# A change to a kernel

A Trainium2 kernel in raw Bass for eight cores. Each change is traced through the code before it is run; then its result is given, and at the end why.

## The inputs

From the reference program:

~~~python
D_MODEL = 1024
BATCH = 8
SEQ = 2048
DEPTH = 2
DEC_BATCH = 128
DEC_SEQ = 8
PAST_LEN = 16384
N_META = 16
D_CONV = D_MODEL
CONV_W = 31
D_POOL = D_MODEL
POOL_WINDOWS = (2, 4, 8, 16)
N_POOL_GROUPS = len(POOL_WINDOWS)
POOL_GC = D_POOL // N_POOL_GROUPS
POOL_MAX = max(POOL_WINDOWS)
D_FF = ((8 * D_MODEL // 3 + 127) // 128) * 128
FFN_CONV_W = 3
D_IN = 2 * D_CONV + D_POOL + 2 * D_MODEL
EPS = 1e-6
def setup_inputs(seed: int = 0) -> dict:
    key = jax.random.key(seed)
    ks = jax.random.split(key, 24)
    f32 = jnp.float32
    nrm = lambda k, shape, s: (jax.random.normal(k, shape, f32) * s)
    return {
        "x_prompt": nrm(ks[0], (BATCH, SEQ, D_MODEL), 1.0),
        "x_sample": nrm(ks[1], (DEC_BATCH, DEC_SEQ, D_MODEL), 1.0),
        "state_conv": nrm(ks[2], (DEPTH, DEC_BATCH, CONV_W - 1, D_CONV), 0.5),
        "state_pool": nrm(ks[3], (DEPTH, DEC_BATCH, POOL_MAX - 1, D_POOL), 1.0),
        "state_ffn": nrm(ks[4], (DEPTH, DEC_BATCH, FFN_CONV_W - 1, 2 * D_FF), 1.0),
        "meta_tokens": nrm(ks[5], (N_META, D_MODEL), 1.0),
        "norm1_g": 1.0 + nrm(ks[6], (DEPTH, D_MODEL), 0.02),
        "w_in": nrm(ks[7], (DEPTH, D_MODEL, D_IN), D_MODEL ** -0.5),
        "conv_dw": nrm(ks[8], (DEPTH, CONV_W, D_CONV), CONV_W ** -0.5),
        "conv_b": nrm(ks[9], (DEPTH, D_CONV), 0.02),
        "ln_g": 1.0 + nrm(ks[10], (DEPTH, D_CONV), 0.02),
        "ln_b": nrm(ks[11], (DEPTH, D_CONV), 0.02),
        "w_conv_out": nrm(ks[12], (DEPTH, D_CONV, D_MODEL), D_CONV ** -0.5),
        "w_pool": nrm(ks[13], (DEPTH, N_POOL_GROUPS, POOL_GC, POOL_GC), POOL_GC ** -0.5),
        "pool_scale": 1.0 + nrm(ks[14], (DEPTH, D_POOL), 0.02),
        "w_out": nrm(ks[15], (DEPTH, D_MODEL, D_MODEL), D_MODEL ** -0.5),
        "norm2_g": 1.0 + nrm(ks[16], (DEPTH, D_MODEL), 0.02),
        "w_up": nrm(ks[17], (DEPTH, D_MODEL, 2 * D_FF), D_MODEL ** -0.5),
        "ffn_dw": nrm(ks[18], (DEPTH, FFN_CONV_W, 2 * D_FF), FFN_CONV_W ** -0.5),
        "w_down": nrm(ks[19], (DEPTH, D_FF, D_MODEL), D_FF ** -0.5),
        "final_g": 1.0 + nrm(ks[20], (D_MODEL,), 0.02),
    }
~~~

## The kernel

This version passes the check below. Parts that the changes do not touch are left out, as marked.

~~~python
import numpy as np
from contextlib import ExitStack
import concourse.bass as bass
import concourse.mybir as mybir
from concourse.bass_utils import run_bass_kernel_spmd
F32 = mybir.dt.float32
BF16 = mybir.dt.bfloat16
AF = mybir.ActivationFunctionType
ALU = mybir.AluOpType
D = 1024
NCH = 8
SEQ = 2048
NMETA = 16
NSEQ = 16
DSEQ = 8
NS = NSEQ * DSEQ
NTOK = NMETA + SEQ + NS
DEPTH = 2
DFF = 2816
NF = 22
CW = 31
PWIN = (2, 4, 8, 16)
EPS = 1e-6
NSLOT = 6
NRING = 6
MAXT = 1168
V_N1G, V_CB, V_LNG, V_LNB, V_PS, V_N2G, V_FG = 0, 2, 4, 6, 8, 10, 12
NVEC = 13
class Seg:
    def __init__(self, kind, lo, n, pc):
        self.kind, self.lo, self.n, self.pc = kind, lo, n, pc
class Tile:
    def __init__(self, idx, lo, n, segs):
        self.idx, self.lo, self.n, self.segs = idx, lo, n, segs
class Group:
    def __init__(self, idx, p0, pw, has_s):
        self.idx, self.p0, self.pw, self.has_s = idx, p0, pw, has_s
        self.first, self.last = idx == 0, has_s
        self.tg = pw + (NS if has_s else 0)
        self.tiles = [Tile(i, 512 * i, 512, [Seg("P", 512 * i, 512, 0)]) for i in range(pw // 512)]
        lo = 512 * (pw // 512)
        segs = [Seg("P", lo, pw - lo, 0)] if lo < pw else []
        if has_s:
            segs.append(Seg("S", 0, NS, pw - lo))
        if segs:
            self.tiles.append(Tile(len(self.tiles), lo, pw - lo + (NS if has_s else 0), segs))
        self.nt = len(self.tiles)
        self.end = self.nt - 1
GROUPS = [Group(0, 0, 1024, False), Group(1, 1024, 1040, True)]
class Sig:
    def __init__(self, handle, name, old, step=1):
        self.sem, self.name, self.step = handle, name, step
        self.at = old.at if old else {}
        self.known, self.count = bool(old), 0
    def hit(self, key):
        self.count += self.step
        self.at[key] = self.count
        return self.sem
class Engine:
    def __init__(self, eng):
        self.e, self.seen = eng, {}
    def wait_ge(self, sig, key):
        v = sig.at[key] if sig.known else sig.at.get(key, 0)
        if v > self.seen.get(sig.name, 0):
            self.e.wait_ge(sig.sem, v)
            self.seen[sig.name] = v
SIGS = ("const zsq za zg cv zp pc wp gb wco ga wo ls uv ug gc dn "
        "sq sd sga cs zx pb sgb sgc lsq lm2 lsd lz av gx vx gl "
        "rs hn fha sha glu fhz shz lvar lna lu lu2 cso et pbf pm gat xo d31 d3 fhf shf vt1 vt am xd yf gam").split()
class P:
    def __init__(self, old=None):
        self.nc = nc = bass.Bass("TRN2", target_bir_lowering=False)
        self.es = es = ExitStack()
        self.old = old
        di = lambda name, shape: nc.dram_tensor(name, shape, F32, kind="ExternalInput").ap()
        do = lambda name, shape: nc.dram_tensor(name, shape, F32, kind="ExternalOutput").ap()
        a = self.ap = {}
        a["tokens"] = di("tokens", [128, NCH * NTOK])
        a["old_conv"] = di("old_conv", [DEPTH, NSEQ, 22, D])
        a["old_pool"] = di("old_pool", [DEPTH, NSEQ, 7, D])
        a["state_conv"] = di("state_conv", [DEPTH, 128, NCH * NSEQ * 30])
        a["state_pool"] = di("state_pool", [DEPTH, 128, NCH * NSEQ * 15])
        a["state_ffn"] = di("state_ffn", [DEPTH, 128, 2 * NF * 2 * NSEQ])
        a["vectors"] = di("vectors", [128, NCH * NVEC])
        a["conv_dw"] = di("conv_dw", [DEPTH, 128, NCH * CW])
        a["ffn_dw"] = di("ffn_dw", [DEPTH, 128, 2 * NF * 3])
        a["w_in"] = di("w_in", [DEPTH, 20, 128, 2048])
        a["w_conv_out"] = di("w_conv_out", [DEPTH, 4, 128, 2048])
        a["w_pool"] = di("w_pool", [DEPTH, 4, 128, 512])
        a["w_out"] = di("w_out", [DEPTH, 4, 128, 2048])
        a["w_up"] = di("w_up", [DEPTH, 22, 128, 2048])
# ... lines 92 to 101 left out
        sb = lambda name, shape, dt=BF16: es.enter_context(nc.sbuf_tensor(name, shape, dt))
        self.bank = [es.enter_context(nc.psum_tensor(f"bank{i}", [128, 512], F32)) for i in range(8)]
        self.wslot = [sb(f"wslot{i}", [128, 8, 256]) for i in range(NSLOT)]
        self.ident = sb("ident", [128, 128], F32)
        self.identb = sb("identb", [128, 128])
        self.onesD = sb("onesD", [128, 128])
        self.epsc = sb("epsc", [128, 1], F32)
        self.pd = [[sb(f"pd{g}{i}", [128, 128]) for i in range(2)] for g in range(4)]
        self.rr = [sb(f"rr{g}", [128, 16], F32) for g in range(4)]
        self.rm1 = [sb(f"rm1{g}", [128, 16], F32) for g in range(4)]
        self.vecs = sb("vecs", [128, NCH, NVEC], F32)
        self.cw = [sb(f"cw{l}", [128, NCH, CW], F32) for l in range(DEPTH)]
        self.fw = [sb(f"fw{l}", [128, 2 * NF, 3], F32) for l in range(DEPTH)]
        self.hista = [sb(f"hista{l}", [128, NCH, 30]) for l in range(DEPTH)]
        self.histz = [sb(f"histz{l}", [128, NCH, 15]) for l in range(DEPTH)]
        self.histf = [sb(f"histf{l}", [128, 2 * NF, 2]) for l in range(DEPTH)]
        self.sffn = sb("sffn", [128, 2 * NF, 2 * NSEQ])
        self.tailF = sb("tailF", [128, 2 * NF, 2 + 2 * NSEQ], F32)
        self.x = sb("x", [128, NCH, MAXT], F32)
        self.h = sb("h", [128, NCH, MAXT])
        self.sq = [sb(f"sq{i}", [128, 512]) for i in range(3)]
        self.f = [sb(f"f{i}", [128, 512], F32) for i in range(4)]
        with ExitStack() as one:
            self.cs = one.enter_context(nc.sbuf_tensor("cs", [128, NCH, MAXT], BF16))
            self.pm = one.enter_context(nc.sbuf_tensor("pm", [128, NCH, MAXT], BF16))
            self.sconv = one.enter_context(nc.sbuf_tensor("sconv", [128, NCH, NSEQ * 30], BF16))
            self.spool = one.enter_context(nc.sbuf_tensor("spool", [128, NCH, NSEQ * 15], BF16))
        self.act = sb("act", [128, NF, MAXT])
        awid, zwid, fwid = 30 + 1040 + NSEQ * 38, 15 + 1040 + NSEQ * 23, 2 + 1040 + NSEQ * 10
        with ExitStack() as two:
            sbt = lambda name, shape, dt=BF16: two.enter_context(nc.sbuf_tensor(name, shape, dt))
            self.vext = [sbt(f"vext{i}", [128, fwid]) for i in range(2)]
            self.gext = [sbt(f"gext{i}", [128, fwid]) for i in range(2)]
            self.acc = [sbt(f"acc{i}", [128, 512], F32) for i in range(4)]
            self.gl = [sbt(f"gl{i}", [128, 512], F32) for i in range(3)]
            self.d3 = [sbt(f"dg{i}", [128, 3, 128]) for i in range(2)]
        self.zext = [sb(f"zext{i}", [128, zwid]) for i in range(2)]
        self.pbuf = sb("pbuf", [128, 2, MAXT])
        self.sg = [sb(f"sg{i}", [128, 512], F32) for i in range(3)]
        self.lnA = sb("lnA", [128, MAXT], F32)
        self.lnB = sb("lnB", [128, MAXT], F32)
        self.tailA = sb("tailA", [128, NCH, 30 + NS], F32)
        self.tailP = sb("tailP", [128, NCH, 15 + NS], F32)
        self.et = [sb(f"et{i}", [128, 16], F32) for i in range(2)]
        with ExitStack() as three:
            self.aext = [three.enter_context(nc.sbuf_tensor(f"aext{i}", [128, awid], BF16)) for i in range(2)]
            self.d31 = three.enter_context(nc.sbuf_tensor("d31", [128, CW, 128], BF16))
        self.lsg = [sb(f"lsg{i}", [128, 512], F32) for i in range(3)]
        self.lz = [sb(f"lz{i}", [128, 512], F32) for i in range(3)]
        was = old.s if old else {}
        self.s = {n: Sig(es.enter_context(nc.semaphore(f"s_{n}")), n, was.get(n)) for n in SIGS}
        dma = lambda n: Sig(es.enter_context(nc.semaphore(n)), n, was.get(n), 16)
        for n in [f"wload{i}" for i in range(NSLOT)] + ["pin", "xin0", "xin1", "xin2", "yout0", "yout1", "yout2", "stin", "sfin", "mout", "fout", "scopy"]:
            self.s[n] = dma(n)
        self.wload = [self.s[f"wload{i}"] for i in range(NSLOT)]
        self.xin = [self.s[f"xin{i}"] for i in range(3)]
        self.yout = [self.s[f"yout{i}"] for i in range(3)]
        self.pe, self.act_e, self.dve = Engine(nc.tensor), Engine(nc.scalar), Engine(nc.vector)
        self.pool, self.sp = Engine(nc.gpsimd), Engine(nc.sync)
        self.plan = weight_plan(a)
        self.wi = {tag: i for i, (tag, _, _) in enumerate(self.plan)}
        self.bk = old.bk if old else {}
def weight_plan(a):
    plan = []
    for G in GROUPS:
# ... lines 167 to 189 left out
def xcols(G, t):
    lo = NCH * (G.p0 + t.lo)
    return slice(lo, lo + NCH * t.n)
def sview(t, G, H):
    w = H + DSEQ
    return t[:, H + G.pw:H + G.pw + NSEQ * w].rearrange("p (s w) -> p s w", w=w)
def ext(t, G, H, seg, back):
    if seg.kind == "P":
        lo = H + seg.lo - back
        return t[:, lo:lo + seg.n]
    return sview(t, G, H)[:, :, H - back:H - back + DSEQ]
def cols(b, seg):
    v = b[:, seg.pc:seg.pc + seg.n]
    return v if seg.kind == "P" else v.rearrange("p (s t) -> p s t", t=DSEQ)
def tails(G, t, H):
    out = []
    for seg in t.segs if G.last else []:
        if seg.kind == "P":
            lo = max(seg.lo, G.pw - H)
            if seg.lo + seg.n > lo:
                out.append(("P", seg.pc + lo - seg.lo, seg.lo + seg.n - lo, lo - (G.pw - H)))
        else:
            out.append(("S", seg.pc, seg.n, H))
    return out
def ab_hook(G, t):
    return 12 * t + 10
def sum_unit(G, u):
    t, c = divmod(u, 12)
    return (G.tiles[t], c) if 0 <= t < G.nt and c < NCH else None
def apply_hook(G, j):
    return ab_hook(G, G.end) + 2 + j
def pe_program(K):
    nc, pe, S, bk = K.nc, K.pe, K.s, K.bk
    freed = {}
    ring = [0]
    def take(name):
        b = ring[0] % NRING
        ring[0] += 1
        bk[name] = b
        return b
    def norm(kind, G, l):
        for t in G.tiles:
            if (kind, "bank6") in freed or "bank6" in freed:
                pe.wait_ge(*freed["bank6"])
            for c in range(NCH):
                i = (kind, G.idx, l, t.idx, c)
                pe.wait_ge(S["sq"], i)
                nc.tensor.matmul(K.bank[6][:, 0:t.n], lhsT=K.onesD[:, :], rhs=K.sq[sq_slot(K, i)][:, 0:t.n],
                                 start=(c == 0), stop=(c == NCH - 1)).then_inc(S["zsq"].hit(i), 1)
            freed["bank6"] = (S["sd"], (kind, G.idx, l, t.idx))
    def weight(*tag):
        i = K.wi[tag]
        pe.wait_ge(K.wload[i % NSLOT], i)
        return K.wslot[i % NSLOT]
    def dense(b, w, cc, src, t, sig, key, nkc=8):
        for kc in range(nkc):
            ins = nc.tensor.matmul(K.bank[b][:, 0:t.n], lhsT=w[:, kc, 128 * cc:128 * (cc + 1)], rhs=src[:, kc, t.lo:t.lo + t.n],
                                   start=(kc == 0), stop=(kc == nkc - 1))
        ins.then_inc(S[sig].hit(key), 1)
    pe.wait_ge(S["const"], "all")
    for G in GROUPS:
        g = G.idx
        for l in range(DEPTH):
            norm("n1", G, l)
            for q in range(4):
                wa, wg = weight("za", g, l, q), weight("zg", g, l, q)
                for cc in range(2):
                    c = 2 * q + cc
                    for t in G.tiles:
                        i = (g, l, c, t.idx)
                        pe.wait_ge(S["hn"], ("n1", g, l, t.idx, NCH - 1))
                        b = take(("za",) + i)
                        if b in freed:
                            pe.wait_ge(*freed[b])
                        dense(b, wa, cc, K.h, t, "za", i)
                        freed[b] = (S["glu"], i)
                        b = take(("zg",) + i)
                        if b in freed:
                            pe.wait_ge(*freed[b])
                        dense(b, wg, cc, K.h, t, "zg", i)
                        freed[b] = (S["sga"], i)
                    pe.wait_ge(S["d31"], (g, l, c))
                    pe.wait_ge(S["fha"], (g, l, c))
                    ae = K.aext[c % 2]
                    for t in G.tiles:
                        i = (g, l, c, t.idx)
                        b = take(("cv",) + i)
                        if b in freed:
                            pe.wait_ge(*freed[b])
                        pe.wait_ge(S["glu"], i)
                        for seg in t.segs:
                            for k in range(CW):
                                ins = nc.tensor.matmul(cols(K.bank[b], seg), lhsT=K.d31[:, k, :], rhs=ext(ae, G, 30, seg, CW - 1 - k),
                                                       start=(k == 0), stop=(k == CW - 1))
                        ins.then_inc(S["cv"].hit(i), 1)
                        freed[b] = (S["cs"], i)
            hook = [0]
            def ln_sums():
                u = hook[0] - 2
                hook[0] += 1
                if sum_unit(G, u):
                    t, c = sum_unit(G, u)
                    i = (g, l, t.idx, c)
                    if c == 0 and t.idx > 0:
                        pe.wait_ge(S["lna"], (g, l, t.idx - 1))
                    elif c == 0 and "ln" in freed:
                        pe.wait_ge(*freed["ln"])
                        pe.wait_ge(*freed["bank6"])
                    elif c == 0:
                        pe.wait_ge(*freed["bank6"])
                    pe.wait_ge(S["cs"], (g, l, c, t.idx))
                    nc.tensor.matmul(K.bank[6][:, 0:t.n], lhsT=K.onesD[:, :], rhs=K.cs[:, c, t.lo:t.lo + t.n],
                                     start=(c == 0), stop=(c == NCH - 1))
                    pe.wait_ge(S["lsq"], i)
                    nc.tensor.matmul(K.bank[7][:, 0:t.n], lhsT=K.onesD[:, :], rhs=K.sq[sq_slot(K, ("ln",) + i)][:, 0:t.n],
                                     start=(c == 0), stop=(c == NCH - 1)).then_inc(S["ls"].hit(i), 1)
                    if t.idx == G.end and c == NCH - 1:
                        freed["ln"] = freed["bank6"] = (S["lna"], (g, l, t.idx))
            for q in range(4):
# ... lines 309 to 313 left out
                        b = take(("zp",) + i)
                        if b in freed:
                            pe.wait_ge(*freed[b])
                        dense(b, wz, cc, K.h, t, "zp", i)
                        freed[b] = (S["zx"], i)
                        ln_sums()
                for cc in range(2):
                    pe.wait_ge(S["fhz"], (g, l, 2 * q + cc))
                    for t in G.tiles:
                        i = (g, l, 2 * q + cc, t.idx)
                        b = take(("pc",) + i)
                        if b in freed:
                            pe.wait_ge(*freed[b])
                        pe.wait_ge(S["zx"], i)
                        for seg in t.segs:
                            for j in range(win):
                                ins = nc.tensor.matmul(cols(K.bank[b], seg), lhsT=K.pd[q][0 if j == 0 else 1][:, :],
                                                       rhs=ext(K.zext[cc], G, 15, seg, j), start=(j == 0), stop=(j == win - 1))
                        ins.then_inc(S["pc"].hit(i), 1)
                        freed[b] = (S["pbf"], i) if G.first and t.idx == 0 else (S["pb"], i)
                        ln_sums()
                wp, wg = weight("wp", g, l, q), weight("gb", g, l, q)
                for cc in range(2):
                    for t in G.tiles:
# ... lines 338 to 341 left out
                        for c2 in range(2):
                            pe.wait_ge(S["pb"], (g, l, 2 * q + c2, t.idx))
                            if G.first and t.idx == 0:
                                pe.wait_ge(S["pbf"], (g, l, 2 * q + c2, t.idx))
                        dense(b, wp, cc, K.pbuf, t, "wp", i, nkc=2)
                        freed[b] = (S["pm"], i)
# ... lines 348 to 432 left out
def sq_slot(K, key):
    return K.bk.get(("sq", key), 0)
def act_program(K):
    nc, act, S, bk = K.nc, K.act_e, K.s, K.bk
    sqs, sgs, lsgs, accs, gls = [], [], [], [], []
    def square(key, src, n, sig):
        i = len(sqs)
        if i >= 3:
            act.wait_ge(*sqs[i - 3])
        bk[("sq", key)] = i % 3
        nc.scalar.activation(out=K.sq[i % 3][:, 0:n], in_=src, func=AF.Square).then_inc(S[sig].hit(key[1:] if sig == "lsq" else key), 1)
        sqs.append((S["ls"], key[1:]) if sig == "lsq" else (S["zsq"], key))
    def norm(kind, G, l):
        for t in G.tiles:
            for c in range(NCH):
                i = (kind, G.idx, l, t.idx, c)
                if kind == "n1" and l == 0:
                    act.wait_ge(K.xin[t.idx], G.idx)
                elif kind == "n2":
                    act.wait_ge(S["xo"], (G.idx, l, c, t.idx))
                else:
                    act.wait_ge(S["xd"], (G.idx, l - 1 if kind == "n1" else DEPTH - 1, c, t.idx))
                square(i, K.x[:, c, t.lo:t.lo + t.n], t.n, "sq")
            act.wait_ge(S["zsq"], (kind, G.idx, l, t.idx, NCH - 1))
            if sds:
                act.wait_ge(S["rs"], sds[-1])
            i = (kind, G.idx, l, t.idx)
            nc.scalar.activation(out=K.f[0][:, 0:t.n], in_=K.bank[6][:, 0:t.n], func=AF.Sqrt,
                                 bias=K.epsc[:, 0:1]).then_inc(S["sd"].hit(i), 1)
            sds.append(i)
    def sg_take():
        i = len(sgs)
        if i >= 3:
            act.wait_ge(*sgs[i - 3])
        return i % 3
    sds = []
    act.wait_ge(S["const"], "all")
    act.wait_ge(S["pin"], "all")
    for G in GROUPS:
        g = G.idx
        for l in range(DEPTH):
            norm("n1", G, l)
            for c in range(NCH):
                for t in G.tiles:
                    i = (g, l, c, t.idx)
                    act.wait_ge(S["zg"], i)
                    s = sg_take()
                    bk[("sg", "a") + i] = s
                    nc.scalar.activation(out=K.sg[s][:, 0:t.n], in_=K.bank[bk.get(("zg",) + i, 0)][:, 0:t.n],
                                         func=AF.Sigmoid).then_inc(S["sga"].hit(i), 1)
                    sgs.append((S["glu"], i))
                for t in G.tiles:
                    i = (g, l, c, t.idx)
                    act.wait_ge(S["cv"], i)
                    nc.scalar.activation(out=K.cs[:, c, t.lo:t.lo + t.n], in_=K.bank[bk.get(("cv",) + i, 0)][:, 0:t.n], func=AF.Identity,
                                         bias=K.vecs[:, c, V_CB + l:V_CB + l + 1]).then_inc(S["cs"].hit(i), 1)
            hook = [0]
            def ln_work():
                u = hook[0]
                hook[0] += 1
                if sum_unit(G, u):
                    t, c = sum_unit(G, u)
                    act.wait_ge(S["cs"], (g, l, c, t.idx))
                    square(("ln", g, l, t.idx, c), K.cs[:, c, t.lo:t.lo + t.n], t.n, "lsq")
                for t in G.tiles:
                    i = (g, l, t.idx)
                    if u == ab_hook(G, t.idx):
                        act.wait_ge(S["ls"], i + (NCH - 1,))
                        if sds:
                            act.wait_ge(S["rs"], sds[-1])
                        if t.idx > 0:
                            act.wait_ge(S["lna"], (g, l, t.idx - 1))
                        nc.scalar.activation(out=K.f[0][:, 0:t.n], in_=K.bank[6][:, 0:t.n], func=AF.Square).then_inc(S["lm2"].hit(i), 1)
                        act.wait_ge(S["lvar"], i)
                        nc.scalar.activation(out=K.f[0][:, 0:t.n], in_=K.f[1][:, 0:t.n], func=AF.Sqrt,
                                             bias=K.epsc[:, 0:1]).then_inc(S["lsd"].hit(i), 1)
                j = u - apply_hook(G, 0)
                if 0 <= j < NCH * G.nt:
                    ln_apply(j)
            def ln_apply(j):
# ... lines 513 to 524 left out
                nc.scalar.activation(out=K.lz[k % 3][:, 0:t.n], in_=u_[:, 0:t.n], func=AF.Identity, scale=gc,
                                     bias=bc).then_inc(S["lz"].hit(i), 1)
                lsgs.append((S["cso"], i))
            if G.last and l > 0:
                act.wait_ge(S["mout"], ("nps", l - 1))
            for q in range(4):
                for cc in range(2):
                    for t in G.tiles:
# ... lines 533 to 537 left out
                        if q > 0:
                            act.wait_ge(S["pc"], (g, l, c - 2, G.end))
                            if not G.last:
                                act.wait_ge(S["shz"], (g, l, c - 2))
                            if G.first:
                                act.wait_ge(S["pbf"], (g, l, c - 2, 0))
                        for kind, pl, m, tl in tails(G, t, 15):
                            nc.scalar.activation(out=K.tailP[:, c, tl:tl + m], in_=bz[:, pl:pl + m], func=AF.Copy)
                        for seg in t.segs:
                            ins = nc.scalar.activation(out=ext(K.zext[cc], G, 15, seg, 0), in_=cols(bz, seg), func=AF.Copy)
                        ins.then_inc(S["zx"].hit(i), 1)
                for cc in range(2):
                    for t in G.tiles:
                        i = (g, l, 2 * q + cc, t.idx)
                        ln_work()
                        act.wait_ge(S["pc"], i)
                        if q > 0:
                            act.wait_ge(S["wp"], (g, l, 2 * q - 1, t.idx))
                        nc.scalar.activation(out=K.pbuf[:, cc, t.lo:t.lo + t.n], in_=K.bank[bk.get(("pc",) + i, 0)][:, 0:t.n],
                                             func=AF.Copy).then_inc(S["pb"].hit(i), 1)
                for cc in range(2):
                    for t in G.tiles:
# ... lines 560 to 564 left out
                        nc.scalar.activation(out=K.sg[s][:, 0:t.n], in_=K.bank[bk.get(("gb",) + i, 0)][:, 0:t.n],
                                             func=AF.Sigmoid).then_inc(S["sgb"].hit(i), 1)
                        sgs.append((S["pm"], i))
            while hook[0] < apply_hook(G, NCH * G.nt):
# ... lines 569 to 627 left out
def dve_program(K):
    nc, dve, S, bk = K.nc, K.dve, K.s, K.bk
    def norm(kind, G, l, v):
        for t in G.tiles:
            i = (kind, G.idx, l, t.idx)
            dve.wait_ge(S["sd"], i)
            if hns:
                dve.wait_ge(*hns[-1])
            nc.vector.reciprocal(out=K.f[1][:, 0:t.n], in_=K.f[0][:, 0:t.n]).then_inc(S["rs"].hit(i), 1)
            dve.wait_ge(S["rs"], i)
            for c in range(NCH):
                x = K.x[:, c, t.lo:t.lo + t.n]
                sig, key = ("yf", (G.idx, t.idx, c)) if kind == "fin" else ("hn", i + (c,))
                nc.vector.scalar_tensor_tensor(out=x if kind == "fin" else K.h[:, c, t.lo:t.lo + t.n], in0=x, scalar=K.vecs[:, c, v:v + 1],
                                               in1=K.f[1][:, 0:t.n], op0=ALU.mult, op1=ALU.mult).then_inc(S[sig].hit(key), 1)
            hns.append((S[sig], key))
    def fill(G, buf, H, hist, state, sig, key):
        if G.first:
            ins = nc.vector.memset(buf[:, 0:H], 0.0)
        else:
            ins = nc.vector.tensor_copy(out=buf[:, 0:H], in_=hist)
        if G.has_s:
            ins = nc.vector.tensor_copy(out=sview(buf, G, H)[:, :, 0:H], in_=state.rearrange("p (s r) -> p s r", r=H))
        ins.then_inc(S[sig].hit(key), 1)
    hns = []
    dve.wait_ge(S["const"], "all")
    dve.wait_ge(S["pin"], "all")
    for G in GROUPS:
        g = G.idx
        for l in range(DEPTH):
            if l == 0:
                for t in G.tiles:
                    dve.wait_ge(K.xin[t.idx], g)
            if G.has_s:
                dve.wait_ge(S["stin"], ("p", l))
            if G.last and l > 0:
                dve.wait_ge(S["mout"], ("nps", l - 1))
            norm("n1", G, l, V_N1G + l)
            for c in range(NCH):
                ae = K.aext[c % 2]
                if c == 0 and (g, l) != (0, 0):
                    pg, pl_ = (g, l - 1) if l else (g - 1, DEPTH - 1)
                    dve.wait_ge(S["cso"], (pg, pl_, GROUPS[pg].end, NCH - 1))
                if c > 0:
                    dve.wait_ge(S["cv"], (g, l, c - 1, G.end))
                nc.vector.tensor_tensor(out=K.d31[:], in0=K.identb[:].unsqueeze(1).to_broadcast([128, CW, 128]),
                                        in1=K.cw[l][:, c, :].unsqueeze(2).to_broadcast([128, CW, 128]),
                                        op=ALU.mult).then_inc(S["d31"].hit((g, l, c)), 1)
                if g > 0:
                    dve.wait_ge(S["sha"], (g - 1, l, c))
                if c > 1 and not G.last:
                    dve.wait_ge(S["sha"], (g, l, c - 2))
                fill(G, ae, 30, K.hista[l][:, c, :], K.sconv[:, c, :], "fha", (g, l, c))
                for t in G.tiles:
# ... lines 682 to 687 left out
                    for seg in t.segs:
                        ins = nc.vector.tensor_tensor(out=ext(ae, G, 30, seg, 0), in0=cols(ba, seg), in1=cols(s, seg), op=ALU.mult)
                    ins.then_inc(S["glu"].hit(i), 1)
                if not G.last:
                    dve.wait_ge(S["glu"], (g, l, c, G.end))
                    nc.vector.tensor_copy(out=K.hista[l][:, c, :], in_=ae[:, G.pw:G.pw + 30]).then_inc(S["sha"].hit((g, l, c)), 1)
            hook = [0]
            def ln_work():
                u = hook[0]
                hook[0] += 1
                for t in G.tiles:
                    i = (g, l, t.idx)
                    if u == ab_hook(G, t.idx):
                        A, B = K.lnA[:, t.lo:t.lo + t.n], K.lnB[:, t.lo:t.lo + t.n]
                        dve.wait_ge(S["lm2"], i)
                        dve.wait_ge(S["ls"], i + (NCH - 1,))
                        dve.wait_ge(*hns[-1])
                        if t.idx > 0:
                            dve.wait_ge(S["lsd"], (g, l, t.idx - 1))
                        nc.vector.tensor_tensor(out=K.f[1][:, 0:t.n], in0=K.bank[7][:, 0:t.n], in1=K.f[0][:, 0:t.n],
                                                op=ALU.subtract).then_inc(S["lvar"].hit(i), 1)
                        dve.wait_ge(S["lsd"], i)
                        nc.vector.reciprocal(out=A, in_=K.f[0][:, 0:t.n]).then_inc(S["lu"].hit(("A",) + i), 1)
                        dve.wait_ge(S["lu"], ("A",) + i)
                        nc.vector.scalar_tensor_tensor(out=B, in0=K.bank[6][:, 0:t.n], scalar=-1.0, in1=A, op0=ALU.mult,
                                                       op1=ALU.mult).then_inc(S["lna"].hit(i), 1)
                j = u - apply_hook(G, 0)
                if 0 <= j < NCH * G.nt:
                    t, c = G.tiles[j // NCH], j % NCH
                    i = (g, l, t.idx, c)
                    dve.wait_ge(S["lna"], (g, l, t.idx))
                    if j >= 3:
                        t3, c3 = G.tiles[(j - 3) // NCH], (j - 3) % NCH
                        dve.wait_ge(S["lz"], (g, l, t3.idx, c3))
                    elif j == 0:
                        dve.wait_ge(S["lna"], (g, l, G.end))
                    u_ = K.f[1 + j % 3]
                    nc.vector.tensor_tensor(out=u_[:, 0:t.n], in0=K.cs[:, c, t.lo:t.lo + t.n], in1=K.lnA[:, t.lo:t.lo + t.n],
                                            op=ALU.mult).then_inc(S["lu"].hit(i), 1)
                    dve.wait_ge(S["lu"], i)
                    nc.vector.tensor_tensor(out=u_[:, 0:t.n], in0=u_[:, 0:t.n], in1=K.lnB[:, t.lo:t.lo + t.n],
                                            op=ALU.add).then_inc(S["lu2"].hit(i), 1)
                j -= 2
                if 0 <= j < NCH * G.nt:
                    t, c = G.tiles[j // NCH], j % NCH
                    i = (g, l, t.idx, c)
                    k = bk.get(("ls",) + i, 0)
                    dve.wait_ge(S["lz"], i)
                    nc.vector.tensor_tensor(out=K.cs[:, c, t.lo:t.lo + t.n], in0=K.lz[k][:, 0:t.n], in1=K.lsg[k][:, 0:t.n],
                                            op=ALU.mult).then_inc(S["cso"].hit(i), 1)
# ... lines 738 to 753 left out
                        nc.vector.tensor_copy(out=K.histz[l][:, c, :], in_=K.zext[cc][:, G.pw:G.pw + 15]).then_inc(S["shz"].hit((g, l, c)), 1)
# ... lines 755 to 793 left out
                    nc.vector.tensor_tensor(out=pm, in0=s, in1=pm, op=ALU.add).then_inc(S["gat"].hit(i), 1)
# ... lines 795 to 807 left out
            def gate(f, t):
                i = (g, l, f, t.idx)
                dve.wait_ge(S["gl"], i)
                dve.wait_ge(S["vt"], i)
                nc.vector.tensor_tensor(out=K.act[:, f, t.lo:t.lo + t.n], in0=K.acc[bk.get(("acc",) + i, 0)][:, 0:t.n],
                                        in1=K.gl[bk.get(("gl",) + i, 0)][:, 0:t.n], op=ALU.mult).then_inc(S["am"].hit(i), 1)
            for f in range(NF):
# ... lines 815 to 843 left out
                if not G.last:
                    dve.wait_ge(S["vx"], (g, l, f, G.end))
                    dve.wait_ge(S["gx"], (g, l, f, G.end))
                    nc.vector.tensor_copy(out=K.histf[l][:, f, :], in_=ve[:, G.pw:G.pw + 2])
                    nc.vector.tensor_copy(out=K.histf[l][:, NF + f, :], in_=ge[:, G.pw:G.pw + 2]).then_inc(S["shf"].hit((g, l, f)), 1)
            gate(*late)
            for d in range(NCH):
                for t in G.tiles:
                    i = (g, l, d, t.idx)
                    x = K.x[:, d, t.lo:t.lo + t.n]
                    dve.wait_ge(S["dn"], i)
                    nc.vector.tensor_tensor(out=x, in0=K.bank[bk.get(("dn",) + i, 0)][:, 0:t.n], in1=x, op=ALU.add).then_inc(S["xd"].hit(i), 1)
            dve.wait_ge(S["xd"], (g, l, NCH - 1, G.end))
        norm("fin", G, 0, V_FG)
pbfs = []
def pool_program(K):
    nc, pool, S = K.nc, K.pool, K.s
    P_ = nc.gpsimd
    P_.memset(K.ident[:], 0.0).then_inc(S["const"].hit("zero"), 1)
    pool.wait_ge(S["const"], "zero")
    P_.affine_select(out=K.ident[:], in_=K.ident[:], pattern=[[-1, 128]], compare_op=ALU.not_equal, fill=1.0, base=0,
                     channel_multiplier=1).then_inc(S["const"].hit("ident"), 1)
    pool.wait_ge(S["const"], "ident")
    P_.tensor_copy(out=K.identb[:], in_=K.ident[:])
    P_.memset(K.onesD[:], 1.0 / D)
    P_.memset(K.epsc[:], EPS)
    for g, win in enumerate(PWIN):
        P_.tensor_scalar(out=K.pd[g][0][:], in0=K.ident[:], scalar1=1.0 / win - 1.0, scalar2=None, op0=ALU.mult)
        P_.tensor_scalar(out=K.pd[g][1][:], in0=K.ident[:], scalar1=1.0 / win, scalar2=None, op0=ALU.mult)
        P_.memset(K.rr[g][:], 1.0)
        P_.memset(K.rm1[g][:], 0.0).then_inc(S["const"].hit(("r", g)), 1)
        pool.wait_ge(S["const"], ("r", g))
        for t in range(win - 1):
            P_.memset(K.rr[g][:, t:t + 1], float(win) / (t + 1))
            P_.memset(K.rm1[g][:, t:t + 1], float(win) / (t + 1) - 1.0)
    P_.memset(K.epsc[:], EPS).then_inc(S["const"].hit("all"), 1)
    def load_weight(i):
        tag, src, nkc = K.plan[i]
        if i >= NSLOT:
            kind, g, l, q = K.plan[i - NSLOT][0][0:4]
            pool.wait_ge(S[kind], (g, l, 2 * q + 1, GROUPS[g].end))
        P_.dma_start(out=K.wslot[i % NSLOT][:, 0:nkc, :].rearrange("p c n -> p (c n)"),
                     in_=src[:, 0:256 * nkc]).then_inc(K.wload[i % NSLOT].hit(i), 16)
    for i, (tag, _, _) in enumerate(K.plan):
        kind, g, l, q = tag[0:4]
        if (kind, q) == ("zg", 1) and GROUPS[g].has_s:
            pg, pl_ = (g, l - 1) if l else (g - 1, DEPTH - 1)
            if pg >= 0:
                pool.wait_ge(S["dn"], (pg, pl_, NCH - 1, GROUPS[pg].end))
            P_.dma_start(out=K.sconv[:].rearrange("p c n -> p (c n)"), in_=K.ap["state_conv"][l]).then_inc(S["stin"].hit(("c", l)), 16)
            P_.dma_start(out=K.spool[:].rearrange("p c n -> p (c n)"), in_=K.ap["state_pool"][l]).then_inc(S["stin"].hit(("p", l)), 16)
            P_.dma_start(out=K.sffn[:].rearrange("p c n -> p (c n)"), in_=K.ap["state_ffn"][l]).then_inc(S["sfin"].hit(l), 16)
        load_weight(i)
def sp_program(K):
    nc, sp, S, a = K.nc, K.sp, K.s, K.ap
    v3 = lambda t: t.rearrange("p c n -> p (c n)")
    def load_x(G, t):
        if G.idx > 0 and t.idx <= GROUPS[G.idx - 1].end:
            sp.wait_ge(K.yout[t.idx], G.idx - 1)
        nc.sync.dma_start(out=K.x[:, :, t.lo:t.lo + t.n], in_=a["tokens"][:, xcols(G, t)].rearrange("p (c n) -> p c n", n=t.n)
                          ).then_inc(K.xin[t.idx].hit(G.idx), 16)
    nc.sync.dma_start(out=v3(K.vecs[:]), in_=a["vectors"][:, :]).then_inc(S["pin"].hit("vecs"), 16)
    for l in range(DEPTH):
        nc.sync.dma_start(out=v3(K.cw[l][:]), in_=a["conv_dw"][l]).then_inc(S["pin"].hit(("cw", l)), 16)
        nc.sync.dma_start(out=v3(K.fw[l][:]), in_=a["ffn_dw"][l]).then_inc(S["pin"].hit("all"), 16)
    for t in GROUPS[0].tiles:
        load_x(GROUPS[0], t)
    for l in range(DEPTH):
        nc.sync.dma_start(out=a["ncs_old"][l], in_=a["old_conv"][l]).then_inc(S["scopy"].hit(("c", l)), 16)
        nc.sync.dma_start(out=a["nps_old"][l], in_=a["old_pool"][l]).then_inc(S["scopy"].hit(("p", l)), 16)
    for G in GROUPS:
        g = G.idx
        if g > 0:
            for t in G.tiles:
                load_x(G, t)
        if G.last:
            for l in range(DEPTH):
                sp.wait_ge(S["glu"], (g, l, NCH - 1, G.end))
                nc.sync.dma_start(out=a["ncp"][l].rearrange("p (c n) -> p c n", n=30), in_=K.tailA[:, :, 0:30]).then_inc(S["mout"].hit(("ncp", l)), 16)
                nc.sync.dma_start(out=a["ncs"][l].rearrange("p (c n) -> p c n", n=NS), in_=K.tailA[:, :, 30:30 + NS]).then_inc(S["mout"].hit(("ncs", l)), 16)
                sp.wait_ge(S["zx"], (g, l, NCH - 1, G.end))
                nc.sync.dma_start(out=a["npp"][l].rearrange("p (c n) -> p c n", n=15), in_=K.tailP[:, :, 0:15]).then_inc(S["mout"].hit(("npp", l)), 16)
                nc.sync.dma_start(out=a["nps"][l].rearrange("p (c n) -> p c n", n=NS), in_=K.tailP[:, :, 15:15 + NS]).then_inc(S["mout"].hit(("nps", l)), 16)
                sp.wait_ge(S["gx"], (g, l, NF - 1, G.end))
                nc.sync.dma_start(out=a["nfp"][l].rearrange("p (c n) -> p c n", n=2), in_=K.tailF[:, :, 0:2]).then_inc(S["fout"].hit(("nfp", l)), 16)
                nc.sync.dma_start(out=a["nfs"][l].rearrange("p (c n) -> p c n", n=2 * NSEQ), in_=K.tailF[:, :, 2:2 + 2 * NSEQ]).then_inc(S["fout"].hit(("nfs", l)), 16)
        for t in G.tiles:
            sp.wait_ge(S["yf"], (g, t.idx, NCH - 1))
            nc.sync.dma_start(out=a["y"][:, xcols(G, t)].rearrange("p (c n) -> p c n", n=t.n), in_=K.x[:, :, t.lo:t.lo + t.n]
                              ).then_inc(K.yout[t.idx].hit(g), 16)
    sp.wait_ge(S["scopy"], ("p", DEPTH - 1))
    sp.wait_ge(S["mout"], ("nps", DEPTH - 1))
    sp.wait_ge(S["fout"], ("nfs", DEPTH - 1))
    for t in GROUPS[-1].tiles:
        sp.wait_ge(K.yout[t.idx], GROUPS[-1].idx)
def emit(old=None):
    K = P(old)
# ... lines 941 to 948 left out
def build():
    return emit(emit(None)).nc
def kernel(x_prompt, x_sample, state_conv, state_pool, state_ffn, meta_tokens,
# ... lines 952 to 954 left out
    f = lambda v: np.ascontiguousarray(np.asarray(v, dtype=np.float32))
    def chunks(v):
        v = f(v)
        lead, (r, c) = v.shape[:-2], v.shape[-2:]
        v = np.moveaxis(v.reshape(lead + (r, c // 128, 128)), -1, -3)
        return f(np.swapaxes(v, -1, -2).reshape(lead + (128, c // 128 * r)))
    def blocks(w):
        w = f(w)
        d, r, c = w.shape
        return f(w.reshape(d, r // 128, 128, c // 256, 256).transpose(0, 3, 2, 1, 4).reshape(d, c // 256, 128, r // 128 * 256))
    def unchunk(v, r):
        lead = v.shape[:-2]
        v = v.reshape(lead + (128, -1, r))
        return np.moveaxis(v, -3, -1).swapaxes(-3, -2).reshape(lead + (r, -1))
    vecs = np.stack([norm1_g[0], norm1_g[1], conv_b[0], conv_b[1], ln_g[0], ln_g[1], ln_b[0], ln_b[1],
                     pool_scale[0], pool_scale[1], norm2_g[0], norm2_g[1], final_g])
    wp = f(w_pool).reshape(DEPTH, 4, 2, 128, 256).transpose(0, 1, 3, 2, 4).reshape(DEPTH, 4, 128, 512)
    shared = {
        "vectors": chunks(vecs), "conv_dw": chunks(conv_dw), "ffn_dw": chunks(ffn_dw),
        "w_in": blocks(w_in), "w_conv_out": blocks(w_conv_out), "w_pool": f(wp), "w_out": blocks(w_out),
        "w_up": blocks(w_up), "w_down": blocks(w_down),
    }
    tiles = [(G.p0 + t.lo, t.n) for G in GROUPS for t in G.tiles]
    xp, xs, sc, sp, sf, mt = f(x_prompt), f(x_sample), f(state_conv), f(state_pool), f(state_ffn), f(meta_tokens)
    in_maps = []
# ... lines 980 to 1003 left out
    return (np.stack(yp), np.concatenate(ys), np.stack(ncp, axis=1), np.stack(npp, axis=1), np.stack(nfp, axis=1),
            np.concatenate(ncs, axis=1), np.concatenate(nps, axis=1), np.concatenate(nfs, axis=1))
~~~

## The check

Each version is built for the chip and then run in the instruction-level simulator with its race detector on. The run must end, and the outputs must be finite and agree with the reference within bounds. A version can fail by a data race, a semaphore race, a deadlock, NaN or inf, wrong values, a read of memory that it has not written, or a refusal by the build. The simulator fills memory that was never written with NaN and refuses most reads of bytes that still belong to an earlier tile.

## Change 1, to the kernel above

~~~diff
--- before.py
+++ after.py
@@ -19,6 +19,7 @@
 DFF = 2816
 NF = 22
 CW = 31
+CJ = 8
 PWIN = (2, 4, 8, 16)
 EPS = 1e-6
 NSLOT = 6
@@ -66,7 +67,7 @@
             self.seen[sig.name] = v
 SIGS = ("const zsq za zg cv zp pc wp gb wco ga wo ls uv ug gc dn "
         "sq sd sga cs zx pb sgb sgc lsq lm2 lsd lz av gx vx gl "
-        "rs hn fha sha glu fhz shz lvar lna lu lu2 cso et pbf pm gat xo d31 d3 fhf shf vt1 vt am xd yf gam").split()
+        "rs hn fha sha glu fhz shz lvar lna lu lu2 cso et pbf pm gat xo mask dcv d3 fhf shf vt1 vt am xd yf gam").split()
 class P:
     def __init__(self, old=None):
         self.nc = nc = bass.Bass("TRN2", target_bir_lowering=False)
@@ -82,7 +83,7 @@
         a["state_pool"] = di("state_pool", [DEPTH, 128, NCH * NSEQ * 15])
         a["state_ffn"] = di("state_ffn", [DEPTH, 128, 2 * NF * 2 * NSEQ])
         a["vectors"] = di("vectors", [128, NCH * NVEC])
-        a["conv_dw"] = di("conv_dw", [DEPTH, 128, NCH * CW])
+        a["conv_dw"] = di("conv_dw", [DEPTH, 128, NCH * CJ * 4])
         a["ffn_dw"] = di("ffn_dw", [DEPTH, 128, 2 * NF * 3])
         a["w_in"] = di("w_in", [DEPTH, 20, 128, 2048])
         a["w_conv_out"] = di("w_conv_out", [DEPTH, 4, 128, 2048])
@@ -110,7 +111,8 @@
         self.rr = [sb(f"rr{g}", [128, 16], F32) for g in range(4)]
         self.rm1 = [sb(f"rm1{g}", [128, 16], F32) for g in range(4)]
         self.vecs = sb("vecs", [128, NCH, NVEC], F32)
-        self.cw = [sb(f"cw{l}", [128, NCH, CW], F32) for l in range(DEPTH)]
+        self.cw = [sb(f"cw{l}", [128, NCH, CJ * 4], F32) for l in range(DEPTH)]
+        self.mask = sb("mask", [128, 32])
         self.fw = [sb(f"fw{l}", [128, 2 * NF, 3], F32) for l in range(DEPTH)]
         self.hista = [sb(f"hista{l}", [128, NCH, 30]) for l in range(DEPTH)]
         self.histz = [sb(f"histz{l}", [128, NCH, 15]) for l in range(DEPTH)]
@@ -121,13 +123,16 @@
         self.h = sb("h", [128, NCH, MAXT])
         self.sq = [sb(f"sq{i}", [128, 512]) for i in range(3)]
         self.f = [sb(f"f{i}", [128, 512], F32) for i in range(4)]
+        self.awid = awid = 30 + 1040 + NSEQ * 38
         with ExitStack() as one:
             self.cs = one.enter_context(nc.sbuf_tensor("cs", [128, NCH, MAXT], BF16))
+            with ExitStack() as four:
+                self.shift = [four.enter_context(nc.sbuf_tensor("shift0", [128, 4, self.awid], BF16))]
             self.pm = one.enter_context(nc.sbuf_tensor("pm", [128, NCH, MAXT], BF16))
             self.sconv = one.enter_context(nc.sbuf_tensor("sconv", [128, NCH, NSEQ * 30], BF16))
             self.spool = one.enter_context(nc.sbuf_tensor("spool", [128, NCH, NSEQ * 15], BF16))
         self.act = sb("act", [128, NF, MAXT])
-        awid, zwid, fwid = 30 + 1040 + NSEQ * 38, 15 + 1040 + NSEQ * 23, 2 + 1040 + NSEQ * 10
+        zwid, fwid = 15 + 1040 + NSEQ * 23, 2 + 1040 + NSEQ * 10
         with ExitStack() as two:
             sbt = lambda name, shape, dt=BF16: two.enter_context(nc.sbuf_tensor(name, shape, dt))
             self.vext = [sbt(f"vext{i}", [128, fwid]) for i in range(2)]
@@ -138,22 +143,28 @@
         self.zext = [sb(f"zext{i}", [128, zwid]) for i in range(2)]
         self.pbuf = sb("pbuf", [128, 2, MAXT])
         self.sg = [sb(f"sg{i}", [128, 512], F32) for i in range(3)]
+        with ExitStack() as five:
+            self.shift.append(five.enter_context(nc.sbuf_tensor("shift1", [128, 4, awid], BF16)))
         self.lnA = sb("lnA", [128, MAXT], F32)
         self.lnB = sb("lnB", [128, MAXT], F32)
+        self.lz = [sb("lz0", [128, 512], F32)]
+        self.lnrest = sb("lnrest", [128, 4 * awid - 4 * MAXT - 1024])
         self.tailA = sb("tailA", [128, NCH, 30 + NS], F32)
         self.tailP = sb("tailP", [128, NCH, 15 + NS], F32)
         self.et = [sb(f"et{i}", [128, 16], F32) for i in range(2)]
         with ExitStack() as three:
-            self.aext = [three.enter_context(nc.sbuf_tensor(f"aext{i}", [128, awid], BF16)) for i in range(2)]
-            self.d31 = three.enter_context(nc.sbuf_tensor("d31", [128, CW, 128], BF16))
+            self.aful = [three.enter_context(nc.sbuf_tensor(f"aext{i}", [128, 3 + awid], BF16)) for i in range(2)]
+            self.dcv = [three.enter_context(nc.sbuf_tensor(f"dcv{i}", [128, CJ * 4, 32], BF16)) for i in range(2)]
+        self.aext = [b[:, 3:] for b in self.aful]
         self.lsg = [sb(f"lsg{i}", [128, 512], F32) for i in range(3)]
-        self.lz = [sb(f"lz{i}", [128, 512], F32) for i in range(3)]
+        self.lz += [sb(f"lz{i}", [128, 512], F32) for i in (1, 2)]
         was = old.s if old else {}
         self.s = {n: Sig(es.enter_context(nc.semaphore(f"s_{n}")), n, was.get(n)) for n in SIGS}
         dma = lambda n: Sig(es.enter_context(nc.semaphore(n)), n, was.get(n), 16)
-        for n in [f"wload{i}" for i in range(NSLOT)] + ["pin", "xin0", "xin1", "xin2", "yout0", "yout1", "yout2", "stin", "sfin", "mout", "fout", "scopy"]:
+        for n in [f"wload{i}" for i in range(NSLOT)] + ["pin", "rin0", "rin1", "xin0", "xin1", "xin2", "yout0", "yout1", "yout2", "stin", "sfin", "mout", "fout", "scopy"]:
             self.s[n] = dma(n)
         self.wload = [self.s[f"wload{i}"] for i in range(NSLOT)]
+        self.rin = [self.s["rin0"], self.s["rin1"]]
         self.xin = [self.s[f"xin{i}"] for i in range(3)]
         self.yout = [self.s[f"yout{i}"] for i in range(3)]
         self.pe, self.act_e, self.dve = Engine(nc.tensor), Engine(nc.scalar), Engine(nc.vector)
@@ -251,6 +262,22 @@
         g = G.idx
         for l in range(DEPTH):
             norm("n1", G, l)
+            def conv(c):
+                r, w = K.shift[c % 2], K.dcv[c % 2]
+                pe.wait_ge(S["dcv"], (g, l, c))
+                for t in G.tiles:
+                    i = (g, l, c, t.idx)
+                    b = take(("cv",) + i)
+                    if b in freed:
+                        pe.wait_ge(*freed[b])
+                    pe.wait_ge(K.rin[c % 2], (g, l, c))
+                    for seg in t.segs:
+                        for j in range(CJ):
+                            for q in range(4):
+                                ins = nc.tensor.matmul(cols(K.bank[b][32 * q:32 * q + 32, :], seg), lhsT=w[:, 4 * j + q, :],
+                                                       rhs=ext(r[:, q, :], G, 30, seg, 4 * j), start=(j == 0), stop=(j == CJ - 1))
+                    ins.then_inc(S["cv"].hit(i), 1)
+                    freed[b] = (S["cs"], i)
             for q in range(4):
                 wa, wg = weight("za", g, l, q), weight("zg", g, l, q)
                 for cc in range(2):
@@ -268,21 +295,8 @@
                             pe.wait_ge(*freed[b])
                         dense(b, wg, cc, K.h, t, "zg", i)
                         freed[b] = (S["sga"], i)
-                    pe.wait_ge(S["d31"], (g, l, c))
-                    pe.wait_ge(S["fha"], (g, l, c))
-                    ae = K.aext[c % 2]
-                    for t in G.tiles:
-                        i = (g, l, c, t.idx)
-                        b = take(("cv",) + i)
-                        if b in freed:
-                            pe.wait_ge(*freed[b])
-                        pe.wait_ge(S["glu"], i)
-                        for seg in t.segs:
-                            for k in range(CW):
-                                ins = nc.tensor.matmul(cols(K.bank[b], seg), lhsT=K.d31[:, k, :], rhs=ext(ae, G, 30, seg, CW - 1 - k),
-                                                       start=(k == 0), stop=(k == CW - 1))
-                        ins.then_inc(S["cv"].hit(i), 1)
-                        freed[b] = (S["cs"], i)
+                    if c > 0:
+                        conv(c - 1)
             hook = [0]
             def ln_sums():
                 u = hook[0] - 2
@@ -317,6 +331,8 @@
                         dense(b, wz, cc, K.h, t, "zp", i)
                         freed[b] = (S["zx"], i)
                         ln_sums()
+                if q == 0:
+                    conv(NCH - 1)
                 for cc in range(2):
                     pe.wait_ge(S["fhz"], (g, l, 2 * q + cc))
                     for t in G.tiles:
@@ -472,6 +488,12 @@
         g = G.idx
         for l in range(DEPTH):
             norm("n1", G, l)
+            def conv_out(c):
+                for t in G.tiles:
+                    i = (g, l, c, t.idx)
+                    act.wait_ge(S["cv"], i)
+                    nc.scalar.activation(out=K.cs[:, c, t.lo:t.lo + t.n], in_=K.bank[bk.get(("cv",) + i, 0)][:, 0:t.n], func=AF.Identity,
+                                         bias=K.vecs[:, c, V_CB + l:V_CB + l + 1]).then_inc(S["cs"].hit(i), 1)
             for c in range(NCH):
                 for t in G.tiles:
                     i = (g, l, c, t.idx)
@@ -481,11 +503,8 @@
                     nc.scalar.activation(out=K.sg[s][:, 0:t.n], in_=K.bank[bk.get(("zg",) + i, 0)][:, 0:t.n],
                                          func=AF.Sigmoid).then_inc(S["sga"].hit(i), 1)
                     sgs.append((S["glu"], i))
-                for t in G.tiles:
-                    i = (g, l, c, t.idx)
-                    act.wait_ge(S["cv"], i)
-                    nc.scalar.activation(out=K.cs[:, c, t.lo:t.lo + t.n], in_=K.bank[bk.get(("cv",) + i, 0)][:, 0:t.n], func=AF.Identity,
-                                         bias=K.vecs[:, c, V_CB + l:V_CB + l + 1]).then_inc(S["cs"].hit(i), 1)
+                if c > 0:
+                    conv_out(c - 1)
             hook = [0]
             def ln_work():
                 u = hook[0]
@@ -546,6 +565,8 @@
                         for seg in t.segs:
                             ins = nc.scalar.activation(out=ext(K.zext[cc], G, 15, seg, 0), in_=cols(bz, seg), func=AF.Copy)
                         ins.then_inc(S["zx"].hit(i), 1)
+                if q == 0:
+                    conv_out(NCH - 1)
                 for cc in range(2):
                     for t in G.tiles:
                         i = (g, l, 2 * q + cc, t.idx)
@@ -651,6 +672,10 @@
         ins.then_inc(S[sig].hit(key), 1)
     hns = []
     dve.wait_ge(S["const"], "all")
+    for q in range(4):
+        ins = nc.vector.tensor_copy(out=K.mask[32 * q:32 * q + 32, :], in_=K.ident[32 * q:32 * q + 32, 32 * q:32 * q + 32])
+    ins.then_inc(S["mask"].hit("all"), 1)
+    dve.wait_ge(S["mask"], "all")
     dve.wait_ge(S["pin"], "all")
     for G in GROUPS:
         g = G.idx
@@ -668,11 +693,13 @@
                 if c == 0 and (g, l) != (0, 0):
                     pg, pl_ = (g, l - 1) if l else (g - 1, DEPTH - 1)
                     dve.wait_ge(S["cso"], (pg, pl_, GROUPS[pg].end, NCH - 1))
-                if c > 0:
-                    dve.wait_ge(S["cv"], (g, l, c - 1, G.end))
-                nc.vector.tensor_tensor(out=K.d31[:], in0=K.identb[:].unsqueeze(1).to_broadcast([128, CW, 128]),
-                                        in1=K.cw[l][:, c, :].unsqueeze(2).to_broadcast([128, CW, 128]),
-                                        op=ALU.mult).then_inc(S["d31"].hit((g, l, c)), 1)
+                if c > 1:
+                    dve.wait_ge(S["cv"], (g, l, c - 2, G.end))
+                    dve.wait_ge(K.rin[c % 2], (g, l, c - 2))
+                nc.vector.tensor_tensor(out=K.dcv[c % 2][:], in0=K.mask[:].unsqueeze(1).to_broadcast([128, CJ * 4, 32]),
+                                        in1=K.cw[l][:, c, :].unsqueeze(2).to_broadcast([128, CJ * 4, 32]),
+                                        op=ALU.mult).then_inc(S["dcv"].hit((g, l, c)), 1)
+                nc.vector.memset(K.aful[c % 2][:, 0:3], 0.0)
                 if g > 0:
                     dve.wait_ge(S["sha"], (g - 1, l, c))
                 if c > 1 and not G.last:
@@ -916,9 +943,18 @@
         if g > 0:
             for t in G.tiles:
                 load_x(G, t)
-        if G.last:
-            for l in range(DEPTH):
-                sp.wait_ge(S["glu"], (g, l, NCH - 1, G.end))
+        wid = 30 + G.pw + (NSEQ * 38 if G.has_s else 0)
+        for l in range(DEPTH):
+            for c in range(NCH):
+                if c > 1:
+                    sp.wait_ge(S["cv"], (g, l, c - 2, G.end))
+                sp.wait_ge(S["fha"], (g, l, c))
+                sp.wait_ge(S["glu"], (g, l, c, G.end))
+                for q in range(4):
+                    for sh in range(4):
+                        nc.sync.dma_start(out=K.shift[c % 2][32 * sh:32 * sh + 32, q, 0:wid],
+                                          in_=K.aful[c % 2][32 * q:32 * q + 32, 3 - sh:3 - sh + wid]).then_inc(K.rin[c % 2].hit((g, l, c)), 16)
+            if G.last:
                 nc.sync.dma_start(out=a["ncp"][l].rearrange("p (c n) -> p c n", n=30), in_=K.tailA[:, :, 0:30]).then_inc(S["mout"].hit(("ncp", l)), 16)
                 nc.sync.dma_start(out=a["ncs"][l].rearrange("p (c n) -> p c n", n=NS), in_=K.tailA[:, :, 30:30 + NS]).then_inc(S["mout"].hit(("ncs", l)), 16)
                 sp.wait_ge(S["zx"], (g, l, NCH - 1, G.end))
@@ -968,9 +1004,11 @@
         return np.moveaxis(v, -3, -1).swapaxes(-3, -2).reshape(lead + (r, -1))
     vecs = np.stack([norm1_g[0], norm1_g[1], conv_b[0], conv_b[1], ln_g[0], ln_g[1], ln_b[0], ln_b[1],
                      pool_scale[0], pool_scale[1], norm2_g[0], norm2_g[1], final_g])
+    taps = np.concatenate([f(conv_dw)[:, ::-1], np.zeros((DEPTH, 1, D), np.float32)], axis=1)
+    taps = taps.reshape(DEPTH, CJ, 4, NCH, 4, 32).transpose(0, 2, 5, 3, 1, 4).reshape(DEPTH, 128, NCH * CJ * 4)
     wp = f(w_pool).reshape(DEPTH, 4, 2, 128, 256).transpose(0, 1, 3, 2, 4).reshape(DEPTH, 4, 128, 512)
     shared = {
-        "vectors": chunks(vecs), "conv_dw": chunks(conv_dw), "ffn_dw": chunks(ffn_dw),
+        "vectors": chunks(vecs), "conv_dw": f(taps), "ffn_dw": chunks(ffn_dw),
         "w_in": blocks(w_in), "w_conv_out": blocks(w_conv_out), "w_pool": f(wp), "w_out": blocks(w_out),
         "w_up": blocks(w_up), "w_down": blocks(w_down),
     }
~~~

### Trace

1. The hunks, in diff order.
 - `CJ = 8`; signals `fha` stays, `d31` goes, `mask` and `dcv` come.
 - DRAM `conv_dw` and SBUF `cw` grow from 31 to 32 columns per chunk; `mask` [128, 32] is new.
 - `shift0` is allocated after `cs` and released at once, so `pm` takes its address. `shift1` is released in the same way under `lnA, lnB, lz0, lnrest`.
 - `aext` becomes a view from column 3 of `aful`; `dcv` has two buffers in place of `d31`; semaphores `rin0/1` are new.
 - PE: `conv(c)` runs one chunk late, with four 32-column outputs; `conv(7)` follows the `zp` loop of q=0.
 - ACT: `conv_out` moves the same way. DVE builds `mask` and `dcv` and zeroes the pad. SP issues 16 DMAs per chunk. The host repacks the taps.

2. Space: `awid` = 30+1040+608 = 1678. A shift buffer has 4·1678·2 = 13424 bytes. Beneath it `lnA` and `lnB` take 4672 each, `lz0` 2048, `lnrest` (6712−4672−1024)·2 = 2032: exactly 13424.
 Up to `f` the buffers add to about 109696 bytes (weights 24576, `x` 37376, `h` 18688, `f` 8192, the rest about 20.9 KB). `act` adds 51392, against 48896 for the `one` group. Then come `zext` 5692, `pbuf` 4672, `sg` 6144, shift region 13424, tails and `et` 9760, and `three` at 2·3362+2·2048 = 10820.
 The sum is 211600. The Trainium skill's SBUF page gives about 208 KiB. The growth is only about 380 bytes: +4208 before `three`, −3828 inside it. About 1,200 bytes remain, and odd sizes such as 3362 need little padding.

3. Does the arithmetic hold? The DMA puts `aful[32q+m, 3-sh+x]` into `shift[32sh+m, q, x]`, which is `aext[x-sh]`. Reading with back `4*j` therefore gives a back of 4j+sh for channel 32q+m.
 The taps are reversed, so index b is `conv_dw[30-b]`, as the removed `CW - 1 - k` had it. The transpose `(0, 2, 5, 3, 1, 4)` gives sh, m, c, j, q: partition 32sh+m, column 4j+q. `w[:, 4 * j + q, :]` multiplies that by the mask, so output row m sums over the four sh. Index 31 is a zero tap. The values agree.

4. Are all bytes read by the shift DMAs written? For sh=3 the source starts at column 0, which `memset(K.aful[c % 2][:, 0:3], 0.0)` writes. For sh=0 it ends at 3+`wid`; in group 1 that is 1681, the buffer's exact width. History comes from `fill`, prompt and sample columns from `glu`, and every 38-wide sample window is filled by 30+8.
 At back 31 the first sample reads the preceding prompt column or window: finite, times zero. Group 0 has `wid` 1054 and no sample segment, so nothing unwritten is met.

5. Order before the DMAs: SP waits `fha` (c) and `glu` (c, end). The pad memset has no increment, but it precedes `fill` on VectorE, whose queue is strict FIFO, and the increment waited for belongs to a later engine instruction.
 Each `rin` increment is 16, and 16 DMAs share one key: 256 per chunk, and `at[key]` keeps the last total. Chunk 0 gives 256 on `rin0`, chunk 2 gives 512, chunk 6 gives 1024; the next layer goes on. Can another chunk's increments fill a wait? SP issues chunk c only after `cv` (c-2), and PE raised that after waiting for the full `rin` (c-2). VectorE's own wait on `rin` (c-2) stands ahead of the `fha` (c) that SP needs. Only one chunk per semaphore is in flight.

6. Reuse of `aful` and `dcv`: at c=2 VectorE waits `cv` (0, end) and `rin0` = 256, so matmuls and copies are finished. c=0 and c=1 of a new layer follow the wait on the last `cso`. That chain passes through `lz`, `lna`, the last `ls` and PE after `conv(7)`, which waited for `rin1`. The `lsg/lz1/lz2` overlay is therefore quiet. The part of `ln_apply` left out is not needed for this.

7. Is `shift0` overwritten by `pm` too early? `conv(6)` is issued at c=7, before the z section; `pm` comes from `wp` products. Matmuls complete in program order, so a `wp` signal follows `conv(6)`. The reverse: next layer's chunk-0 DMA waits `glu` (0, end), which needs `hn`, the squares, `xd` and finally `dn`; reads of `act` and `pm` are over. `sconv` starts at 37376 in that region and `shift0` ends at 32112.

8. `shift1` is the tighter case, because `conv(7)` is late. `lnA` for tile 0 is written at u=10 after `ls` (0, c=7). PE's sum for c=7 first waits `cs` (c=7), and in group 1 the q=0 `zp` loop uses hooks 0..5, units −2..3. Unit 7 thus comes after `conv(7)` has been issued for all three tiles, and `ls` fires on a later matmul. `lz0` follows `lna`.
 `shift1` also covers `acc[3]`, `gl` and `d3` of the released `two` group. Those are used in the FFN, after `conv(7)` and before the `dn` that precedes the next chunk 1. No overlap is open.

9. Deadlock? Group 1, c=0 takes banks 4,5,0,1,2,3. c=1 takes them again, on `glu` (0) and `sga` (0). `conv(0)` takes 4,5,0 on `glu/sga` of c=1, which VectorE reaches without a `cv` wait. c=2 takes 1,2,3,4,5,0, the last three freed by `cs` (0): ACT does `conv_out(0)` after its c=1 sigmoids. VectorE at c=2 needs `cv` (0), already issued on PE. At c=7 `conv(6)` repeats the pattern.
 After the six `zp` outputs, `conv(7)` needs `zx`, which ACT does before `conv_out(7)`. ACT's units in that loop reach c=5 only, with `cs` (5) present; a square at unit 3 needs `ls` (0), from PE hook 2. SP's tail outputs for layer 0 wait `gx`, before layer 1 needs a shift. Nothing is circular.

10. Operands: output slices start at partitions 0/32/64/96, which the TensorE page of the Trainium skill allows as column tiles. Four groups open in one bank sit in four quadrants, and `first_mm` clears per bank × quadrant. Segment P is finished before S starts, so cleared bits do no harm. `cv` on the last matmul covers all quadrants because completion is in order. Mask copies keep their partitions; bf16 at byte 6 is element-aligned; DMA rows step through dim 0.

11. Removed waits: PE's `fha` and `glu` now stand in SP, with `rin` handed to PE. SP's old `glu` wait before `ncp` is covered by the c=7 trip. `mask` is awaited before `dcv`, and `pin` before `cw`.

12. Nothing followed to a failure. The riskiest access is `conv(7)` reading `shift1` beneath `lnA`; the wait on `ls` at `NCH - 1` closes it. What remains open is the build's view of the tight SBUF total and of the 32-column outputs. The forecast is a pass.

Verdict before the run: it passes the check (chance of passing: 80 in 100).

### Result

The version passed the check. It also gave the right result on a Trainium2 chip.

## Why change 1 passed

A near version failed with a data race:

~~~text
RaceCondition: Serialization hazard (Pool instruction with Q7 core 2 reading SBUF partitions 32-47 then Pool instruction with Q7 core 0 reading SBUF partitions 32-47): the earlier instruction is Pool instruction #7 and engine Pool is only synchronized with Pool instructions through #6 when the current instruction issues; two Q7 cores both reading, or both writing, the same 16 SBUF partitions at the same time can corrupt data and hang the Pool engine (seen on trn2 hardware). Make the Pool engine wait for the earlier instruction's completion before it issues the current one.
Earlier instruction:
[cut]
~~~

From that version to this one:

~~~diff
--- before.py
+++ after.py
@@ -68,5 +68,5 @@
 SIGS = ("const zsq za zg cv zp pc wp gb wco ga wo ls uv ug gc dn "
         "sq sd sga cs zx pb sgb sgc lsq lm2 lsd lz av gx vx gl "
-        "rs hn fha sha glu fhz shz lvar lna lu lu2 cso et pbf pm gat xo dcv d3 fhf shf vt1 vt am xd yf gam").split()
+        "rs hn fha sha glu fhz shz lvar lna lu lu2 cso et pbf pm gat xo mask dcv d3 fhf shf vt1 vt am xd yf gam").split()
 class P:
     def __init__(self, old=None):
@@ -673,4 +673,8 @@
     hns = []
     dve.wait_ge(S["const"], "all")
+    for q in range(4):
+        ins = nc.vector.tensor_copy(out=K.mask[32 * q:32 * q + 32, :], in_=K.ident[32 * q:32 * q + 32, 32 * q:32 * q + 32])
+    ins.then_inc(S["mask"].hit("all"), 1)
+    dve.wait_ge(S["mask"], "all")
     dve.wait_ge(S["pin"], "all")
     for G in GROUPS:
@@ -889,6 +893,4 @@
     pool.wait_ge(S["const"], "ident")
     P_.tensor_copy(out=K.identb[:], in_=K.ident[:])
-    for q in range(4):
-        P_.tensor_copy(out=K.mask[32 * q:32 * q + 32, :], in_=K.ident[32 * q:32 * q + 32, 32 * q:32 * q + 32])
     P_.memset(K.onesD[:], 1.0 / D)
     P_.memset(K.epsc[:], EPS)
~~~

The late `conv(7)` and the two overlaid shift buffers look riskiest, but the place that broke one version earlier is the building of `mask`. The near version built it on the Pool engine, right after `P_.tensor_copy(out=K.identb[:], in_=K.ident[:])`, with four copies whose operands start at partitions 0, 32, 64 and 96.

The rule behind the message is that in a Pool compute instruction the Q7 cores are counted from the operand's start partition. For the full-height `identb` copy, partitions 32-47 of `ident` belong to core 2; for the copy starting at 32 they belong to core 0. No Pool wait stood between them, so two cores could read the same 16 partitions at once. The message names core 2, core 0 and partitions 32-47. The instructions themselves are cut, but the printed code leaves one pair: before the mask copies only the `identb` copy reads those partitions as core 2 with no Pool wait after it, and only the q=1 mask copy reads them as core 0.

This version issues the copies as `nc.vector.tensor_copy`, after `dve.wait_ge(S["const"], "all")`, so `ident` is complete and no Q7 core takes part. VectorE runs its queue in order, the last copy increments `mask`, and `dve.wait_ge(S["mask"], "all")` precedes the `dcv` product that reads it. The remaining printed Pool setup instructions that read `ident` all start at partition 0.

The trace in hindsight. The forecast was right. Steps 4 to 9 decided it: written bytes, per-semaphore DMA counts, reuse, the two overlays and the bank order. Step 10 covered the mask only with "Mask copies keep their partitions" and step 11 with "`mask` is awaited before `dcv`"; the choice of VectorE over Pool, where the near version failed, was not examined.

Step 2's "The growth is only about 380 bytes" holds by its own 4208 − 3828, and the total of about 211600 can be recounted from the printed SBUF allocations, apart from a few bytes of padding. The run settles both doubts of step 12: the build accepted the space and the 32-column outputs, and the chip result was right. Recounted: `awid` 1678, 13424 bytes, 256 per chunk on `rin`.

To carry over. When setup copies on 32-partition slices are added on Pool beside full-height Pool instructions over the same tensor, check that each start partition gives the same core for the same partitions, or that a Pool wait separates them; when they move to another engine, check the wait on the source and the wait before the first reader.
